# A change to a kernel

A Trainium2 kernel in Tile. Each change is traced through the code before it is run; then its result is given, and at the end why.

## The inputs

From the reference program:

~~~python
D_MODEL = 2048
BATCH = 1
SEQ = 512
DEPTH = 1
N_META = 16
CONV_W = D_MODEL // 2
N_CONV_GROUPS = 16
CONV_K = 3
RWKV_W = D_MODEL // 2
HEAD_N = 64
N_RWKV_HEADS = RWKV_W // HEAD_N
DECAY_LORA = 96
AAA_LORA = 96
GATE_LORA = 256
D_FF = 5632
FFN_K = 3
RMS_EPS = 1e-6
GN_EPS = 64e-5
DECAY_SCALE = math.exp(-0.5)
CONV_COLS = 3 * CONV_W
RWKV_COLS = 3 * RWKV_W + DECAY_LORA + AAA_LORA + GATE_LORA
IN_COLS = CONV_COLS + RWKV_COLS
kernel_name = "hymba_conv_rwkv7_hybrid_layer"
_drawn_inputs = setup_inputs
def setup_inputs(seed: int = 0) -> dict:
    key = jax.random.key(seed)
    ks = jax.random.split(key, 24)
    f32 = jnp.float32
    nrm = lambda k, shape, s: jax.random.normal(k, shape, f32) * s
    d = D_MODEL
    return {
        "x": nrm(ks[0], (BATCH, SEQ, d), 1.0),
        "meta_tokens": nrm(ks[1], (N_META, d), 1.0),
        "g_pre_mix": 1.0 + nrm(ks[2], (d,), 0.05),
        "w_in": nrm(ks[3], (d, IN_COLS), d ** -0.5),
        "conv_w": nrm(ks[4], (CONV_K, CONV_W), CONV_K ** -0.5),
        "mu_rwkv": jax.random.uniform(ks[5], (RWKV_COLS,), f32, 0.1, 0.9),
        "w_decay_up": nrm(ks[6], (DECAY_LORA, RWKV_W), 0.1 * DECAY_LORA ** -0.5),
        "w0": nrm(ks[7], (RWKV_W,), 0.5) - 0.5,
        "a_up": nrm(ks[8], (AAA_LORA, RWKV_W), 0.1 * AAA_LORA ** -0.5),
        "a0": nrm(ks[9], (RWKV_W,), 0.1),
        "g_up": nrm(ks[10], (GATE_LORA, RWKV_W), GATE_LORA ** -0.5),
        "k_k": 0.85 + nrm(ks[11], (RWKV_W,), 0.05),
        "k_a": 1.0 + nrm(ks[12], (RWKV_W,), 0.05),
        "r_k": nrm(ks[13], (N_RWKV_HEADS, HEAD_N), 0.1),
        "ln_x_w": 1.0 + nrm(ks[14], (RWKV_W,), 0.05),
        "ln_x_b": nrm(ks[15], (RWKV_W,), 0.02),
        "w_out": nrm(ks[16], (CONV_W + RWKV_W, d), (CONV_W + RWKV_W) ** -0.5),
        "g_post_mix": 1.0 + nrm(ks[17], (d,), 0.05),
        "g_pre_ffn": 1.0 + nrm(ks[18], (d,), 0.05),
        "w_gate_up": nrm(ks[19], (d, 2 * D_FF), d ** -0.5),
        "conv_ffn": nrm(ks[20], (FFN_K, D_FF), FFN_K ** -0.5),
        "w_down": nrm(ks[21], (D_FF, d), D_FF ** -0.5),
        "g_post_ffn": 1.0 + nrm(ks[22], (d,), 0.05),
    }
def setup_inputs(seed=0):
    import zlib
    import numpy as np
    out = dict(_drawn_inputs(seed))
    spreads = {}
    factors = {'w_decay_up': 8.0,
     'a_up': 3.415,
     'a0': 2.672,
     'k_k': 8.0,
     'ln_x_w': 3.116,
     'ln_x_b': 7.673}
    for name, (base, spread) in spreads.items():
        noise = np.random.default_rng([zlib.crc32(name.encode()), seed]).standard_normal(out[name].shape)
        drawn = base * np.exp(spread * noise) if base else spread * noise
        out[name] = __import__('jax').numpy.asarray(drawn.astype(out[name].dtype))
    for name, factor in factors.items():
        out[name] = (out[name] * factor).astype(out[name].dtype)
    return out
~~~

## The kernel

This version passes the check below.

~~~python
import math
import concourse.bass as bass
import concourse.tile as tile
from concourse import mybir
F32 = mybir.dt.float32
F32R = mybir.dt.float32r
AF = mybir.ActivationFunctionType
ALU = mybir.AluOpType
AX = mybir.AxisListType
PSUM = bass.MemoryType.PSUM
DRAM = bass.MemoryType.DRAM
D = 2048
SEQ = 512
META = 16
L = SEQ + META
KT = D // 128
CW = 1024
NP = 8
C = 32
NC = 17
LP = NC * C
T0 = META - 2
TY = L - T0
FF = 5632
NF = FF // 128
GF = 4
NG = NF // GF
EPS = 1e-6
GN_EPS = 64e-5
DS = math.exp(-0.5)
def mark(n):
    pass
COLS = {}
NCOL = 0
for _n, _w in (("g_pre", KT), ("mu", 28), ("w0", NP), ("a0", NP), ("k_k", NP), ("k_a", NP), ("r_k", NP),
               ("lnw", NP), ("lnb", NP), ("conv_w", 3 * NP), ("g_post", KT), ("g_ffn", KT),
               ("conv_ffn", 3 * NF), ("g_post_ffn", KT)):
    COLS[_n] = NCOL
    NCOL += _w
T_WD, T_AD, T_GD, T_K, T_R, T_V, T_CC, T_CH, T_CB = 0, 1, 2, 4, 12, 20, 28, 36, 44
NT_IN = 52
KORD = (0, 1, 2, 3, 4, 5, 6, 8, 9, 10, 11, 12, 13, 14, 15, 7)
HP = 2000
D1, D2, D3 = 1.3, 1.3, 1.3
LAG, LATE, RELAX = 8, 6, 0
XB, N1, N2, N3, N4 = 6, 10, 5, 12, 5
PD1, PD2, PD3 = 3.0, 17.0, 2.0
ND, SD, ID, FC, LD, PO = 8.0, 12.0, 50.0, 0.66, 4.5, 4.0
def hymba(tc, I, out, ysp=None):
    nc = tc.nc
    V, S, G, PE, SP = nc.vector, nc.scalar, nc.gpsimd, nc.tensor, nc.sync
    from contextlib import ExitStack
    ctx = ExitStack()
    cp = ctx.enter_context(tc.tile_pool(name="cp", bufs=1))
    ap = ctx.enter_context(tc.tile_pool(name="ap", bufs=1))
    wp = ctx.enter_context(tc.tile_pool(name="wp", bufs=2))
    mp = ctx.enter_context(tc.tile_pool(name="mp", bufs=2, space=PSUM))
    dp = ctx.enter_context(tc.tile_pool(name="dp", bufs=1, space=DRAM))
    par = cp.tile([128, NCOL], F32, name="par")
    SP.dma_start(par, I["par"])
    cst = cp.tile([128, 256 + 64 + 32 + LP], F32, name="cst")
    z0 = cp.tile([128, 1], F32, name="z0")
    V.memset(z0, 0.0)
    S.activation(out=z0, in_=z0, func=AF.Copy, scale=1.0)
    ones = cst[:, 0:128]
    blk = cst[:, 128:256]
    gmask = cst[:, 256:320]
    amask = cst[:, 320:352]
    smask = cst[:, 352:352 + LP]
    omu = cp.tile([128, 28 + NP], F32, name="omu")
    V.tensor_scalar(out=omu[:, :28], in0=par[:, COLS["mu"]:COLS["mu"] + 28], scalar1=-1.0, scalar2=1.0,
                    op0=ALU.mult, op1=ALU.add)
    V.tensor_scalar(out=omu[:, 28:], in0=par[:, COLS["k_a"]:COLS["k_a"] + NP], scalar1=-1.0, scalar2=1.0,
                    op0=ALU.mult, op1=ALU.add)
    def pc(n, i):
        return par[:, COLS[n] + i:COLS[n] + i + 1]
    if ysp is None:
        ysp = dp.tile([KT, 128, TY], F32, name="ysp")
    def wload(src, into=None):
        raw = wp.tile([128, 512], F32, name="raw", bufs=4)
        SP.dma_start(raw, src)
        hi, lo = into or (wp.tile([128, 512], F32R, name="whi"), wp.tile([128, 512], F32R, name="wlo"))
        S.copy(hi, raw)
        V.tensor_tensor(out=lo, in0=raw, in1=hi.bitcast(F32), op=ALU.subtract)
        return hi, lo
    def gemm(src, mov, spans, first=None, into=None, kept=None):
        for ku in range(KT // 4):
            if kept is not None:
                hi, lo = kept[ku]
            else:
                hi, lo = wload(src[ku], into and into[ku]) if ku or first is None else first
            for k4 in range(4):
                k = ku * 4 + k4
                ws = slice(k4 * 128, k4 * 128 + 128)
                xh, xl = mov[k]
                for pi, (w, x) in enumerate(((hi, xh), (hi, xl), (lo, xh))):
                    for o, a, b in spans:
                        PE.matmul(o, w[:, ws], x[:, a:b], start=(k == 0 and pi == 0),
                                  stop=(k == KT - 1 and pi == 2))
                yield
    def run(g):
        for _ in g:
            pass
    def split(x, hi, lo, scale=None):
        if scale is None:
            S.copy(hi, x)
            V.tensor_tensor(out=lo, in0=x, in1=hi.bitcast(F32), op=ALU.subtract)
        else:
            S.activation(out=hi, in_=x, func=AF.Copy, scale=scale)
            V.scalar_tensor_tensor(out=lo, in0=x, scalar=scale, in1=hi.bitcast(F32), op0=ALU.mult, op1=ALU.subtract)
    def a_tiles(k, n):
        hi = ap.tile([128, L], F32R, name=f"ahi{k}")
        lo = ap.tile([128, L], F32R, name=f"alo{k}")
        return hi[:, :n], lo[:, :n]
    def rsqrt_guess(m, r, q):
        S.activation(out=r, in_=m, func=AF.Abs_reciprocal_sqrt)
        S.activation(out=q, in_=r, func=AF.Square)
        V.tensor_tensor(out=q, in0=m, in1=q, op=ALU.mult)
    def rms(ss, r, m, q, psp, tag, pb=2):
        n = r.shape[-1]
        ps = psp.tile([128, 512], F32, name="psn", tag=tag, bufs=pb)[:, :n]
        for i, x in enumerate(ss):
            PE.matmul(ps, ones, x, start=(i == 0), stop=(i == len(ss) - 1))
        V.tensor_scalar(out=m, in0=ps, scalar1=1.0 / D, scalar2=EPS, op0=ALU.mult, op1=ALU.add)
        rsqrt_guess(m, r, q)
        V.tensor_scalar(out=q, in0=q, scalar1=-0.5, scalar2=1.5, op0=ALU.mult, op1=ALU.add)
        V.tensor_tensor(out=r, in0=r, in1=q, op=ALU.mult)
    HL = ((0, 264), (264, 528))
    HY = ((0, 258), (258, TY))
    with tc.tile_pool(name="p1", bufs=1) as p1, tc.tile_pool(name="aux", bufs=2, space=PSUM) as aux, \
            tc.tile_pool(name="st", bufs=2, space=PSUM) as stp, tc.manual_schedule(engines={mybir.EngineType.PE}):
        SUV = []
        for i in range(3):
            t = p1.tile([128, 2, 2, 64], F32, name=f"SUV{i}")
            G.memset(t, 0.0)
            SUV.append(t)
        AT = p1.tile([128, 2, NC, C], F32, name="AT")
        xs = []
        ss = []
        for k in range(KT):
            xr = p1.tile([128, LP], F32, name="krv"[k % 3], bufs=2)[:, :L]
            SP.dma_start(xr, I["xT"][k])
            if k == 2:
                SP.dma_start(cst, I["cst"])
            if k == 0:
                first = wload(I["w_in"][0][0])
            hi, lo = a_tiles(k, L)
            split(xr, hi, lo, pc("g_pre", k))
            xs.append((hi, lo))
            sq = p1.tile([128, LP], F32, name=("sg", "al", "t1", "t2", "t3", "Pi")[k if k < 2 else 2 + k % 4])[:, :L]
            S.activation(out=sq, in_=xr, func=AF.Square)
            if k < 2:
                ss.append(sq)
            else:
                (G, V)[k % 2].tensor_tensor(out=ss[k % 2], in0=ss[k % 2], in1=sq, op=ALU.add)
        norm1 = []
        def inproj(t, halves, into=None):
            ps = mp.tile([128, 2, 512], F32, name="mps")
            yield from gemm(I["w_in"][t], xs, [(ps[:, i, :b - a], a, b) for i, (a, b) in enumerate(halves)],
                            first if t == 0 else None, into)
            return ps
        def evac(ps, t0, o, halves):
            rstd = norm1[0]
            if halves[0][1] - halves[0][0] == halves[1][1] - halves[1][0]:
                n = halves[0][1] - halves[0][0]
                a = halves[0][0]
                V.tensor_tensor(out=o[:, a - t0:a - t0 + 2 * n].rearrange("p (a b) -> p a b", a=2),
                                in0=ps[:, :, :n], in1=rstd[:, a:a + 2 * n].rearrange("p (a b) -> p a b", a=2),
                                op=ALU.mult)
            else:
                for i, (a, b) in enumerate(halves):
                    V.tensor_tensor(out=o[:, a - t0:b - t0], in0=ps[:, i, :b - a], in1=rstd[:, a:b], op=ALU.mult)
        def shift(ps, mi, o):
            z = p1.tile([128, L], F32, name="z", bufs=2)
            evac(ps, 0, z, HL)
            zm = p1.tile([128, L + 1], F32, name="zm")
            G.memset(zm[:, 0:1], 0.0)
            S.activation(out=zm[:, 1:], in_=z, func=AF.Copy, scale=pc("mu", mi))
            V.scalar_tensor_tensor(out=o, in0=z, scalar=omu[:, mi:mi + 1], in1=zm[:, :L], op0=ALU.mult, op1=ALU.add)
        def shifted(t, o):
            shift((yield from inproj(t, HL)), t, o)
        def auxmm(terms, a, b):
            ps = aux.tile([128, 512], F32, name="aux")
            for i, (w, x) in enumerate(terms):
                PE.matmul(ps[:, :b - a], w, x[:, a:b], start=(i == 0), stop=(i == len(terms) - 1))
            return ps[:, :b - a]
        wa = p1.tile([128, 2, L], F32, name="tt")
        gd = p1.tile([128, 2, L], F32, name="bb")
        def lora_in(t):
            if t == T_WD:
                wad = p1.tile([128, 2, 2, NC, 64], F32R, name="XR", bufs=2).rearrange("p a b c d -> p (a b c d)")
                wd, ad = inproj(t, HL), inproj(T_AD, HL, [
                    (wad[:, 1024 * i:1024 * i + 512], wad[:, 1024 * i + 512:1024 * i + 1024]) for i in range(KT // 4)])
                for _ in range(KT):
                    next(wd)
                    yield
                    if _ >= LAG:
                        next(ad)
                        yield
                for _ in range(max(0, LAG - LATE)):
                    next(ad)
                    yield
                ps0 = yield from wd
                rstd = p1.tile([128, L], F32, name="rstd")
                m, q = p1.tile([128, LP], F32, name="t1"), p1.tile([128, LP], F32, name="t2")
                for a, b in HL:
                    rms([x[:, a:b] for x in ss], rstd[:, a:b], m[:, a:b], q[:, a:b], aux, "aux")
                norm1.append(rstd)
                shift(ps0, t, wa[:, 0])
                S.activation(out=wa[:, 0], in_=wa[:, 0], func=AF.Tanh)
                shift((yield from ad), T_AD, wa[:, 1])
            else:
                o = gd[:, t - T_GD]
                yield from shifted(t, o)
                S.activation(out=o, in_=o, func=AF.Sigmoid)
        lsp = [[dp.tile([128, L], F32, name=f"l{n}{P}") for n in range(4)] for P in range(NP)]
        def lora(P, n):
            lw = p1.tile([128, L], F32, name="lw")[:, :256]
            if n < 2:
                SP.dma_start(lw[:, :128], I["lora"][P, :, 128 * n:128 * n + 128])
            else:
                SP.dma_start(lw, I["lora"][P, :, 256:])
            o = p1.tile([128, L], F32, name="lo")
            for a, b in HL:
                if n < 2:
                    ps = auxmm([(lw[:, :128], wa[:, n])], a, b)
                    S.activation(out=o[:, a:b], in_=ps, func=AF.Sigmoid, bias=pc(("w0", "a0")[n], P))
                else:
                    ps = auxmm([(lw[:, :128], gd[:, 0]), (lw[:, 128:], gd[:, 1])], a, b)
                    S.copy(o[:, a:b], ps)
            SP.dma_start(lsp[P][n], o)
            yield (0.9 if n < 2 else 1.8), LD
        def chunked(x):
            return x.rearrange("p (c s) -> p c s", s=C)
        st = {}
        def rkv(P):
            for nm, T in (("k", T_K), ("r", T_R), ("v", T_V)):
                o = p1.tile([128, LP], F32, name=nm, bufs=2)
                G.memset(o[:, L:], 0.0)
                yield from shifted(T + P, o[:, :L])
                st[nm, P] = o
        def prep(P):
            s, p = P // 2, P % 2
            if p == 0:
                st["s", s] = (p1.tile([128, 2, 2, NC, 64], F32, name="XR", bufs=2),
                              p1.tile([128, 2, NC], F32, name="PC", bufs=2))
            XR, PC = st["s", s]
            k, r, v = st.pop(("k", P)), st.pop(("r", P)), st.pop(("v", P))
            sg = p1.tile([128, LP], F32, name="sg")
            G.memset(sg[:, L:], 0.0)
            SP.dma_start(sg[:, :L], lsp[P][0])
            al = p1.tile([128, LP], F32, name="al")
            G.memset(al[:, L:], 0.0)
            SP.dma_start(al[:, :L], lsp[P][1])
            cs = sg
            V.tensor_tensor_scan(out=cs, data0=smask, data1=sg, initial=0.0, op0=ALU.mult, op1=ALU.add)
            Pp = p1.tile([128, NC, C + 1], F32, name="PP")
            G.memset(Pp[:, :, 0:1], 1.0)
            S.activation(out=Pp[:, :, 1:], in_=chunked(cs), func=AF.Exp, scale=-DS)
            G.tensor_scalar(out=PC[:, p], in0=Pp[:, :, C], scalar1=1.0, scalar2=None, op0=ALU.mult)
            Pi = p1.tile([128, LP], F32, name="Pi")
            S.activation(out=Pi, in_=cs, func=AF.Exp, scale=DS)
            kk = p1.tile([128, LP], F32, name="kk")
            S.activation(out=kk, in_=k, func=AF.Copy, scale=pc("k_k", P))
            t1 = p1.tile([128, LP], F32, name="t1")
            t2 = p1.tile([128, LP], F32, name="t2")
            S.activation(out=t1, in_=kk, func=AF.Square)
            t3 = p1.tile([128, LP], F32, name="t3")
            yield 0, PD1
            for a, b in HL:
                ps = auxmm([(blk, t1)], a, b)
                V.tensor_scalar(out=t2[:, a:b], in0=ps, scalar1=1e-24, scalar2=None, op0=ALU.max)
            yield 0.9, PD2
            rsqrt_guess(t2[:, :L], t3[:, :L], t1[:, :L])
            V.scalar_tensor_tensor(out=t3[:, :L], in0=kk[:, :L], scalar=-0.5, in1=t3[:, :L], op0=ALU.mult,
                                   op1=ALU.mult)
            V.scalar_tensor_tensor(out=kk[:, :L], in0=t1[:, :L], scalar=-3.0, in1=t3[:, :L], op0=ALU.add,
                                   op1=ALU.mult)
            for h in range(2):
                q = slice(64 * h, 64 * h + 64)
                V.scalar_tensor_tensor(out=XR[q, h, p, :, :C], in0=chunked(kk[q]), scalar=-1.0,
                                       in1=Pp[q, :, :C], op0=ALU.mult, op1=ALU.mult)
                G.tensor_tensor(out=XR[q, h, p, :, C:], in0=chunked(r[q]), in1=Pp[q, :, 1:], op=ALU.mult)
            bk = p1.tile([128, NC, 64], F32, name="bk")
            G.tensor_tensor(out=kk, in0=kk, in1=al, op=ALU.mult)
            V.tensor_tensor(out=bk[:, :, C:], in0=chunked(kk), in1=chunked(Pi), op=ALU.mult)
            G.tensor_scalar(out=al, in0=al, scalar1=pc("k_a", P), scalar2=omu[:, 28 + P:29 + P], op0=ALU.mult,
                            op1=ALU.add)
            G.tensor_tensor(out=k, in0=k, in1=al, op=ALU.mult)
            V.tensor_tensor(out=bk[:, :, :C], in0=chunked(k), in1=chunked(Pi), op=ALU.mult)
            for c0 in range(0, NC, 8):
                n = min(8, NC - c0)
                ps = aux.tile([128, 8, 64], F32, name="aux")
                for c in range(c0, c0 + n):
                    for h in range(2):
                        q = slice(64 * h, 64 * h + 64)
                        o = slice(64 - 64 * h, 128 - 64 * h)
                        PE.matmul(ps[o, c - c0], bk[q, c], XR[q, h, p, c], start=True, stop=True)
                for h in range(2):
                    o = slice(96 - 64 * h, 128 - 64 * h)
                    V.tensor_tensor(out=AT[32 - 32 * h:64 - 32 * h, p, c0:c0 + n], in0=ps[o, :n, :C],
                                    in1=amask[o].unsqueeze(1).to_broadcast([32, n, C]), op=ALU.mult)
                    o = slice(64 - 64 * h, 128 - 64 * h)
                    V.tensor_tensor(out=XR[o, h, p, c0:c0 + n], in0=ps[o, :n],
                                    in1=gmask[o].unsqueeze(1).to_broadcast([64, n, 64]), op=ALU.mult)
                yield 0.05 * n * 2, PD3
            for h in range(2):
                q = slice(64 * h, 64 * h + 64)
                G.tensor_tensor(out=XR[q, h, p, 1:], in0=XR[q, h, p, 1:],
                                in1=PC[q, p, :NC - 1].unsqueeze(2).to_broadcast([64, NC - 1, 64]), op=ALU.mult)
            V.scalar_tensor_tensor(out=t1, in0=r, scalar=pc("r_k", P), in1=k, op0=ALU.mult, op1=ALU.mult)
            b_ = p1.tile([128, L], F32, name="lo")
            for a, b in HL:
                ps = auxmm([(blk, t1)], a, b)
                V.tensor_tensor(out=b_[:, a:b], in0=ps, in1=v[:, a:b], op=ALU.mult)
            SP.dma_start(lsp[P][3], b_)
            bt = p1.tile([128, NC, 2, C], F32, name="bt", bufs=2)
            V.transpose(bt.rearrange("p c j s -> p (c j s)"), bk.rearrange("p c j -> p (c j)"))
            vt = p1.tile([128, LP], F32, name="vt", bufs=2)
            V.transpose(vt, v)
            st["m", P] = bt, vt
            yield 0.9, 0
        CH = ((0, 9), (9, NC))
        def moves(s):
            BK = [p1.tile([128, 2, 9 - i, 64], F32, name=f"BK{i}") for i in range(2)]
            VT = [p1.tile([128, 9 - i, 64], F32, name=f"VT{i}") for i in range(2)]
            for i, (c0, c1) in enumerate(CH):
                for p in range(2):
                    bt, vt = st["m", 2 * s + p]
                    for q in range(4):
                        h, f = q // 2, (q % 2) * 32
                        r = slice(32 * q, 32 * q + 32)
                        for j in range(2):
                            o = 64 - 64 * h + 32 * j
                            S.copy(BK[i][o:o + 32, p, :c1 - c0, f:f + 32], bt[r, c0:c1, j])
                        o = 64 - 64 * h + 32 * p
                        S.copy(VT[i][o:o + 32, :c1 - c0, f:f + 32], chunked(vt[r])[:, c0:c1])
            return BK, VT
        def inverse(s):
            d1 = dp.tile([4 * NC, C, C], F32, name="d1", bufs=2)
            d2 = dp.tile([4 * NC, C, C], F32, name="d2", bufs=2)
            NQ = 4 * NC
            for h in range(2):
                SP.dma_start(d1[h * 2 * NC:(h + 1) * 2 * NC].rearrange("q s t -> s q t"),
                 AT[32 - 32 * h:64 - 32 * h].rearrange("s p c t -> s (p c) t"))
            bb = p1.tile([128, C, C], F32, name="bb")
            SP.dma_start(bb[:NQ], d1)
            tt = p1.tile([128, C, C], F32, name="tt")
            tm = p1.tile([128, (C - 1) * (C - 1)], F32, name="tm")
            G.memset(tt[:NQ], 0.0)
            G.memset(tt[:NQ].rearrange("q s c -> q (s c)")[:, 0:C * C:C + 1], 1.0)
            for j in range(C - 2, -1, -1):
                n = C - 1 - j
                m = tm[:NQ, :n * n].rearrange("q (c j) -> q c j", c=n)
                V.tensor_tensor(out=m, in0=tt[:NQ, j + 1:, j + 1:].rearrange("q j c -> q c j"),
                                in1=bb[:NQ, j, j + 1:].unsqueeze(1).to_broadcast([NQ, n, n]), op=ALU.mult)
                V.tensor_reduce(out=tt[:NQ, j, j + 1:], in_=m, axis=AX.X, op=ALU.add)
            SP.dma_start(d2, tt[:NQ])
            st["d2", s] = d2
            yield 0, ID
        def scan(s):
            XR, PC = st.pop(("s", s))
            BK, VT = moves(s)
            d2 = st.pop(("d2", s))
            for h in range(2):
                SP.dma_start(AT[96 - 32 * h:128 - 32 * h].rearrange("s p c t -> s (p c) t"),
                             d2[h * 2 * NC:(h + 1) * 2 * NC].rearrange("q s t -> s q t"))
            yield 0, SD
            yt = [p1.tile([128, L], F32, name="yt", bufs=4) for p in range(2)]
            for c in range(NC):
                cur, nxt = SUV[c % 3], SUV[(c + 1) % 3]
                for h in range(2):
                    o = 64 - 64 * h
                    for p in range(2):
                        G.tensor_scalar(out=cur[o:o + 32, h, p], in0=VT[c // 9][o + 32 * p:o + 32 * p + 32, c % 9], scalar1=1.0,
                                        scalar2=None, op0=ALU.mult)
                    if c == 0:
                        G.memset(cur[64 * h:64 * h + 64, h], 0.0)
                x0p = stp.tile([128, 2, 64], F32, name="st")
                for p in range(2):
                    for h in range(2):
                        PE.matmul(x0p[96 - 32 * h:128 - 32 * h, p], XR[:, h, p, c, :C], cur[:, h, p], start=True,
                                  stop=True)
                x0 = p1.tile([128, 2, 64], F32, name="x0", bufs=2)
                V.tensor_copy(x0[64:], x0p[64:])
                yield 0.2, D1
                up = stp.tile([128, 2, 64], F32, name="st")
                for p in range(2):
                    for h in range(2):
                        i = slice(96 - 32 * h, 128 - 32 * h)
                        PE.matmul(up[96 - 64 * h:128 - 64 * h, p], AT[i, p, c], x0[i, p], start=True, stop=True)
                S.copy(cur[96:128, 0], up[96:128])
                V.tensor_copy(cur[32:64, 1], up[32:64])
                yield 0.2, D2
                if c < NC - 1:
                    sp = stp.tile([128, 2, 64], F32, name="st")
                    for h in range(2):
                        q = slice(64 * h, 64 * h + 64)
                        o = slice(64 - 64 * h, 128 - 64 * h)
                        if c:
                            if not h:
                                s0 = p1.tile([128, 2, 64], F32, name="s0", bufs=2)
                            G.tensor_tensor(out=s0[q], in0=cur[q, h],
                                            in1=PC[q, :, c - 1].unsqueeze(2).to_broadcast([64, 2, 64]), op=ALU.mult)
                        for p in range(2):
                            PE.matmul(sp[q, p], BK[c // 9][o, p, c % 9], cur[o, h, p], start=True, stop=True)
                    for h in range(2):
                        q = slice(64 * h, 64 * h + 64)
                        if c:
                            V.tensor_tensor(out=nxt[q, h], in0=sp[q], in1=s0[q], op=ALU.add)
                        else:
                            V.tensor_copy(nxt[q, h], sp[q])
                yp = stp.tile([128, 2, C], F32, name="st")
                for p in range(2):
                    for h in range(2):
                        q = slice(64 * h, 64 * h + 64)
                        PE.matmul(yp[q, p], cur[:, h, p], XR[:, h, p, c, C:], start=True, stop=True)
                n = min(C, L - c * C)
                for p in range(2):
                    S.copy(yt[p][:, c * C:c * C + n], yp[:, p, :n])
                yield 0.75, D3
            for p in range(2):
                st["y", 2 * s + p] = yt[p]
        def norm(s):
            for p in range(2):
                P = 2 * s + p
                y = st.pop(("y", P))
                yc = p1.tile([128, LP], F32, name="sg")[:, :L]
                t1 = p1.tile([128, LP], F32, name="t1")
                t2 = p1.tile([128, LP], F32, name="t2")
                for a, b in HL:
                    ps = auxmm([(blk, y)], a, b)
                    V.scalar_tensor_tensor(out=yc[:, a:b], in0=ps, scalar=-1.0 / 64, in1=y[:, a:b], op0=ALU.mult,
                                           op1=ALU.add)
                S.activation(out=t1[:, :L], in_=yc, func=AF.Square)
                yield 0.9, ND
                t3 = p1.tile([128, LP], F32, name="t3")
                for a, b in HL:
                    ps = auxmm([(blk, t1)], a, b)
                    V.tensor_scalar(out=t2[:, a:b], in0=ps, scalar1=1.0 / 64, scalar2=GN_EPS, op0=ALU.mult,
                                    op1=ALU.add)
                yield 0.9, ND
                rsqrt_guess(t2[:, :L], t3[:, :L], t1[:, :L])
                V.scalar_tensor_tensor(out=t3[:, :L], in0=yc, scalar=-0.5, in1=t3[:, :L], op0=ALU.mult,
                                       op1=ALU.mult)
                V.scalar_tensor_tensor(out=yc, in0=t1[:, :L], scalar=-3.0, in1=t3[:, :L], op0=ALU.add, op1=ALU.mult)
                bv = p1.tile([128, L], F32, name="lw")
                SP.dma_start(bv, lsp[P][3])
                V.scalar_tensor_tensor(out=yc, in0=yc, scalar=pc("lnw", P), in1=bv, op0=ALU.mult,
                                       op1=ALU.add)
                g = p1.tile([128, L], F32, name="lw")
                SP.dma_start(g, lsp[P][2])
                if s < 3:
                    V.scalar_tensor_tensor(out=yc, in0=yc, scalar=pc("lnb", P), in1=g, op0=ALU.add, op1=ALU.mult)
                    SP.dma_start(ysp[NP + P], yc[:, T0:])
                else:
                    o = p1.tile([128, LP], F32, name="k", bufs=2)[:, T0:L]
                    V.scalar_tensor_tensor(out=o, in0=yc[:, T0:], scalar=pc("lnb", P), in1=g[:, T0:], op0=ALU.add,
                                           op1=ALU.mult)
                    ylast[NP + P] = o
        ylast = {}
        HC = ((T0 - 2, T0 - 2 + 258), (T0 + 256, L))
        def conv(j):
            zc = p1.tile([128, TY + 2], F32, name="zm")
            evac((yield from inproj(T_CC + j, HC)), T0 - 2, zc, HC)
            zh = p1.tile([128, TY + 2], F32, name="z", bufs=2)
            evac((yield from inproj(T_CH + j, HC)), T0 - 2, zh, HC)
            G.tensor_tensor(out=zc, in0=zc, in1=zh, op=ALU.mult)
            HB = ((T0, T0 + 258), (T0 + 258, L))
            ps = yield from inproj(T_CB + j, HB)
            u = p1.tile([128, TY], F32, name="lo")
            S.activation(out=u, in_=zc[:, 0:TY], func=AF.Copy, scale=pc("conv_w", j))
            for i in (1, 2):
                V.scalar_tensor_tensor(out=u, in0=zc[:, i:i + TY], scalar=pc("conv_w", i * NP + j), in1=u,
                                       op0=ALU.mult, op1=ALU.add)
            zb = p1.tile([128, TY], F32, name="z", bufs=2)
            evac(ps, T0, zb, HB)
            G.tensor_tensor(out=u, in0=u, in1=zb, op=ALU.mult)
            if j < NP - 1:
                SP.dma_start(ysp[j], u)
            else:
                ylast[j] = u
        done = {}
        lora_at = 0.0
        tasks = []
        def task(name, gen, after, rank):
            tasks.append([rank, name, gen, after, 0.0])
        for P in range(NP):
            s, p = P // 2, P % 2
            for n in range(3):
                task(("lora", P, n), lora(P, n), ([("lorain", 0)] if n < 2 else [("lorain", 2), ("lorain", 3)]), 3 + P / 10 + 2 * (n == 2))
            task(("prep", P), prep(P), [("rkv", P), ("lora", P, 0), ("lora", P, 1)] + ([("prep", P - 1)] if P else [])
                 + (([("begun", "inv", s - 1)] if RELAX else [("inv", s - 1)]) if s else []) + ([("scan", s - 2)] if s > 1 else [])
                 + ([("begun", "scan", s - 1)] if s and p else []), 1)
            if p:
                task(("inv", s), inverse(s), [("prep", P)] + [("lora", i, n) for i in range(NP) for n in range(3)], 0)
                task(("scan", s), scan(s), [("inv", s)] + ([("scan", s - 1)] + ([("norm", s - 2)] if s > 1 else []) if s else []), 0)
                task(("norm", s), norm(s), [("scan", s)], 2)
        rq = [(("rkv", P), rkv(P), [("prep", P - 2)] if P > 1 else []) for P in range(NP)]
        lq = [(("lorain", t), lora_in(t), []) for t in (0, 2, 3)]
        rq = lq[:1] + rq[:1] + lq[1:] + rq[1:]
        cq = [(("conv", j), conv(j), []) for j in range(NP)]
        fills = [rq, cq]
        now = 0.0
        cur = None
        held = None
        while tasks or any(fills) or cur:
            ready = [t for t in tasks if all(a in done for a in t[3])]
            for t in ready:
                t[4] = max([t[4]] + [done[a] for a in t[3]] + [lora_at] * (t[1][0] == "lora"))
            go = [t for t in ready if t[4] <= now and (t[1][0] not in ("prep", "norm") or held in (None, t[1]))]
            if go:
                t = min(go, key=lambda t: t[0])
                mark("%s%d" % t[1][:2])
                done[("begun",) + t[1]] = now
                if t[1][0] in ("prep", "norm"):
                    held = t[1]
                try:
                    with tc.high_priority(offset=HP):
                        cost, delay = next(t[2])
                    now += cost
                    t[4] = now + delay
                    if t[1][0] == "lora":
                        lora_at = t[4]
                except StopIteration:
                    tasks.remove(t)
                    done[t[1]] = now
                    if held == t[1]:
                        held = None
                continue
            if cur is None:
                for q in fills:
                    if q and all(a in done for a in q[0][2]):
                        cur = q.pop(0)
                        break
            if cur is None:
                now = max(now + 0.1, min(t[4] for t in ready))
                continue
            mark("%s%s" % (cur[0] + ("",))[:2])
            try:
                next(cur[1])
                now += FC
            except StopIteration:
                done[cur[0]] = now + PO
                cur = None
        mark("out")
        ys = []
        for i, k in enumerate(KORD):
            if k in ylast:
                yr = ylast[k]
            else:
                yr = p1.tile([128, LP], F32, name="rv"[i % 2], bufs=2)[:, :TY]
                SP.dma_start(yr, ysp[k])
            hi, lo = a_tiles(i, TY)
            split(yr, hi, lo)
            ys.append((hi, lo))
    with tc.tile_pool(name="p2", bufs=2) as p2, tc.tile_pool(name="ps2", bufs=1, space=PSUM) as ps2:
        h = p2.tile([128, KT, TY], F32, name="h", bufs=1)
        def squares(ss, x, m):
            n = x.shape[-1]
            sq = ss if m == 0 else p2.tile([128, TY], F32, name="sq")[:, :n]
            S.activation(out=sq, in_=x, func=AF.Square)
            if m:
                G.tensor_tensor(out=ss, in0=ss, in1=sq, op=ALU.add)
        def halves(name):
            return [p2.tile([128, b - a], F32, name=f"{name}{i}", bufs=1) for i, (a, b) in enumerate(HY)]
        def rms2(ss, r):
            n = r.shape[-1]
            m, q = (p2.tile([128, TY], F32, name="ta")[:, :n] for _ in range(2))
            rms([ss], r, m, q, ps2, "u")
        ss, r1, ss2, r2 = halves("ss"), halves("ra"), halves("sb"), halves("rb")
        hs = [a_tiles(m, TY) for m in range(KT)]
        def mixed(ps, m, i):
            a, b = HY[i]
            squares(ss[i], ps[:, i, :b - a], m)
            S.activation(out=h[:, m, a:b], in_=ps[:, i, :b - a], func=AF.Copy, scale=pc("g_post", m))
        def residual(i):
            a, b = HY[i]
            for m in range(KT):
                xr = p2.tile([128, 264], F32, name="xr", bufs=XB)[:, :b - a]
                SP.dma_start(xr, I["xT"][m, :, T0 + a:T0 + b])
                V.tensor_tensor(out=h[:, m, a:b], in0=h[:, m, a:b], in1=r1[i], op=ALU.mult)
                G.tensor_tensor(out=h[:, m, a:b], in0=h[:, m, a:b], in1=xr, op=ALU.add)
                split(h[:, m, a:b], hs[m][0][:, a:b], hs[m][1][:, a:b], pc("g_ffn", m))
            for m in range(KT):
                squares(ss2[i], h[:, m, a:b], m)
        def half(ps, i):
            a, b = HY[i]
            return [(ps[:, i, :b - a], a, b)]
        for m in range(KT - 2):
            ps = mp.tile([128, 2, 512], F32, name="mps")
            run(gemm(I["w_out"][m], ys, [half(ps, i)[0] for i in range(2)]))
            for i in range(2):
                mixed(ps, m, i)
        acc = p2.tile([128, KT, SEQ], F32R, name="acc", bufs=1)
        with tc.manual_schedule(engines={mybir.EngineType.PE}):
            last = []
            for m in range(KT - 2, KT):
                keep = [tuple(acc[:, ((m - KT + 2) * 4 + ku) * 2 + j] for j in range(2)) for ku in range(KT // 4)]
                ps = mp.tile([128, 2, 512], F32, name="mps")
                run(gemm(I["w_out"][m], ys, half(ps, 0), into=keep))
                mixed(ps, m, 0)
                last.append((ps, keep))
            n = 0
            for m, (ps, keep) in zip(range(KT - 2, KT), last):
                for _ in gemm(None, ys, half(ps, 1), kept=keep):
                    n += 1
                    if n == N1:
                        rms2(ss[0], r1[0])
                        residual(0)
                mixed(ps, m, 1)
            mark('ffn')
            ps = mp.tile([128, 2, 512], F32, name="mps")
            pu = ps2.tile([128, 512], F32, name="u", bufs=2)
            keep = [[(p2.tile([128, SEQ], F32R, name="hhi", bufs=8), p2.tile([128, SEQ], F32R, name="hlo", bufs=8))
                     for _ in range(KT // 4)] for _ in range(2)]
            for i, ((a, b), (c, d)) in enumerate(zip(HY, ((2, 258), (258, TY)))):
                gg = gemm(I["w_gate"][0], hs, half(ps, i), **{("into", "kept")[i]: keep[0]})
                gu = gemm(I["w_up"][0], hs, [(pu[:, c - 2:d - 2], c, d)], **{("into", "kept")[i]: keep[1]})
                for n, _ in enumerate(zip(gg, gu)):
                    if i == 0 and n == N2:
                        rms2(ss[1], r1[1])
                        residual(1)
                    if i == 1 and n == N3:
                        rms2(ss2[0], r2[0])
                run(gu)
        f0 = ps, pu
        hid = {}
        def gateup(f):
            if f:
                ps = mp.tile([128, 2, 512], F32, name="mps")
                pu = ps2.tile([128, 512], F32, name="u", bufs=2)
                run(gemm(I["w_gate"][f], hs, [half(ps, i)[0] for i in range(2)]))
            else:
                ps, pu = f0
                rms2(ss2[1], r2[1])
            zg = p2.tile([128, TY], F32, name="ta")
            for i, (a, b) in enumerate(HY):
                V.tensor_tensor(out=zg[:, a:b], in0=ps[:, i, :b - a], in1=r2[i], op=ALU.mult)
            u = p2.tile([128, SEQ], F32, name="sq")
            S.activation(out=u, in_=zg[:, 0:SEQ], func=AF.Copy, scale=pc("conv_ffn", f))
            for i in (1, 2):
                V.scalar_tensor_tensor(out=u, in0=zg[:, i:i + SEQ], scalar=pc("conv_ffn", i * NF + f), in1=u,
                                       op0=ALU.mult, op1=ALU.add)
            S.activation(out=u, in_=u, func=AF.Silu)
            for i, (a, b) in enumerate(((2, 258), (258, TY))):
                G.tensor_tensor(out=u[:, a - 2:b - 2], in0=u[:, a - 2:b - 2], in1=r2[i][:, 2 - 2 * i:], op=ALU.mult)
            if f:
                run(gemm(I["w_up"][f], hs, [(pu, 2, TY)]))
            V.tensor_tensor(out=u, in0=u, in1=pu, op=ALU.mult)
            hi = p2.tile([128, SEQ], F32R, name="hhi", bufs=8)
            lo = p2.tile([128, SEQ], F32R, name="hlo", bufs=8)
            split(u, hi, lo)
            hid[f] = (hi, lo)
        acc = p2.tile([128, KT, SEQ], F32, name="acc", bufs=1)
        def down(g, a, b, after, keep=None, kept=None):
            for m in range(KT):
                hi, lo = kept[m] if kept else wload(I["w_down"][g, m], keep and keep[m])
                pd = ps2.tile([128, 512], F32, name="d", bufs=2)[:, :b - a]
                for i in range(GF):
                    xh, xl = hid[g * GF + i]
                    ws = slice(i * 128, i * 128 + 128)
                    for pi, (w, x) in enumerate(((hi, xh), (hi, xl), (lo, xh))):
                        PE.matmul(pd, w[:, ws], x[:, a:b], start=(i == 0 and pi == 0), stop=(i == GF - 1 and pi == 2))
                if g == 0:
                    S.copy(acc[:, m, a:b], pd)
                else:
                    V.tensor_tensor(out=acc[:, m, a:b], in0=acc[:, m, a:b], in1=pd, op=ALU.add)
                after(m)
        for g in range(NG):
            for i in range(GF):
                gateup(g * GF + i)
            if g:
                down(g - 1, 0, SEQ, lambda m: None)
        mark('fin')
        HS = SEQ // 2
        keep = [a_tiles(m, SEQ) for m in range(KT)]
        ss3, r3 = halves("ss"), halves("ra")
        def square(i):
            a, b = i * HS, i * HS + HS
            def f(m):
                squares(ss3[i][:, :HS], acc[:, m, a:b], m)
                S.activation(out=acc[:, m, a:b], in_=acc[:, m, a:b], func=AF.Copy, scale=pc("g_post_ffn", m))
            return f
        def finish(i, m, n):
            a, b = i * HS, i * HS + HS
            o = acc[:, m:m + n, a:b]
            V.tensor_tensor(out=o, in0=o, in1=r3[i][:, :HS].unsqueeze(1).to_broadcast([128, n, HS]), op=ALU.mult)
            e = G if i and m % 8 == 6 else V
            e.tensor_tensor(out=o, in0=o, in1=h[:, m:m + n, 2 + a:2 + b], op=ALU.add)
        def store(i, m, n):
            a, b = i * HS, i * HS + HS
            SP.dma_start(out[m:m + n, :, a:b].rearrange("m p t -> p m t"), acc[:, m:m + n, a:b])
        with tc.manual_schedule(engines={mybir.EngineType.PE}):
            down(NG - 1, 0, HS, square(0), keep=keep)
            second = square(1)
            def after(m):
                second(m)
                if m == N4:
                    rms2(ss3[0][:, :HS], r3[0][:, :HS])
                if N4 < m <= N4 + 8:
                    finish(0, 2 * (m - N4 - 1), 2)
                    if (m - N4) % 2 == 0:
                        store(0, 2 * (m - N4 - 2), 4)
            down(NG - 1, HS, SEQ, after, kept=keep)
            rms2(ss3[1][:, :HS], r3[1][:, :HS])
            for m in range(0, KT, 2):
                finish(1, m, 2)
                store(1, m, 2)
    ctx.close()
def layout(np, inp):
    A = {k: np.asarray(v) for k, v in inp.items()}
    r = {}
    x = np.concatenate([A["meta_tokens"], A["x"][0]], axis=0)
    r["xT"] = x.T.reshape(KT, 128, L)
    def tiles(w):
        k, n = w.shape
        return w.reshape(k // 512, 4, 128, n // 128, 128).transpose(3, 0, 2, 1, 4).reshape(n // 128, k // 512, 128, 512)
    w = A["w_in"]
    o = 3 * CW
    def pad(a, n):
        return np.concatenate([a, np.zeros(a.shape[:-1] + (n - a.shape[-1],), a.dtype)], axis=-1)
    o3 = o + 3 * CW
    cols = [pad(w[:, o3:o3 + 96], 128), pad(w[:, o3 + 96:o3 + 192], 128), w[:, o3 + 192:o3 + 448],
            w[:, o + CW:o + 2 * CW], w[:, o:o + CW], w[:, o + 2 * CW:o + 3 * CW],
            w[:, CW:2 * CW], w[:, 2 * CW:3 * CW], w[:, :CW]]
    r["w_in"] = tiles(np.concatenate(cols, axis=1))
    r["w_out"] = tiles(A["w_out"].reshape(KT, 128, D)[list(KORD)].reshape(D, D))
    r["w_gate"] = tiles(A["w_gate_up"][:, :FF])
    r["w_up"] = tiles(A["w_gate_up"][:, FF:])
    r["w_down"] = A["w_down"].reshape(NG, GF, 128, KT, 128).transpose(0, 3, 2, 1, 4).reshape(NG, KT, 128, 512)
    def up(w):
        w = w.reshape(-1, NP, 128).transpose(1, 0, 2)
        return np.concatenate([w, np.zeros((NP, 128 - w.shape[1], 128), w.dtype)], axis=1)
    gup = A["g_up"].reshape(2, 128, NP, 128).transpose(2, 1, 0, 3).reshape(NP, 128, 256)
    r["lora"] = np.concatenate([up(A["w_decay_up"]), up(A["a_up"]), gup], axis=2)
    def col(v):
        return v.reshape(-1, 128).T
    mu = A["mu_rwkv"]
    mo = 3 * CW
    mus = [pad(mu[mo:mo + 96], 128), pad(mu[mo + 96:mo + 192], 128), mu[mo + 192:],
           mu[CW:2 * CW], mu[:CW], mu[2 * CW:3 * CW]]
    r["par"] = np.concatenate([col(v) for v in (
        A["g_pre_mix"], np.concatenate(mus), A["w0"], A["a0"], A["k_k"], A["k_a"], A["r_k"].reshape(-1), A["ln_x_w"],
        A["ln_x_b"], A["conv_w"].reshape(-1), A["g_post_mix"], A["g_pre_ffn"], A["conv_ffn"].reshape(-1),
        A["g_post_ffn"])], axis=1)
    f = np.float32
    pi = np.arange(128)[:, None]
    s = pi % 32
    t = np.arange(32)[None, :]
    isk = (pi // 32) % 2 == 0
    gm = np.concatenate([((s < t) & isk), s <= t], axis=1)
    am = s < t
    blk = (pi // 64) == (np.arange(128)[None, :] // 64)
    sm = np.broadcast_to((np.arange(LP) % C != 0)[None, :], (128, LP))
    r["cst"] = np.concatenate([np.ones((128, 128)), blk, gm, am, sm], axis=1).astype(f)
    return {k: np.ascontiguousarray(v) for k, v in r.items()}
def kernel(**inputs):
    import numpy as np
    import concourse.bacc as bacc
    from concourse.bass_utils import run_bass_kernel_spmd
    arrays = layout(np, inputs)
    nc = bacc.Bacc("TRN2", target_bir_lowering=False, num_devices=1, dynamic_dma_scratch_size=1024)
    I = {k: nc.dram_tensor(k + "_dram", v.shape, mybir.dt.from_np(v.dtype), kind="ExternalInput").ap()
         for k, v in arrays.items()}
    out = nc.dram_tensor("out_dram", (KT, 128, SEQ), F32, kind="ExternalOutput").ap()
    with tile.TileContext(nc, schedule_with_timeline_sim=True) as tc:
        hymba(tc, I, out)
    r = run_bass_kernel_spmd(nc, [{k + "_dram": v for k, v in arrays.items()}], core_ids=[0])
    got = np.asarray(r.results[0]["out_dram"])
    return np.ascontiguousarray(got.reshape(D, SEQ).T)[None]
~~~

## The check

Each version is built for the chip and then run in the instruction-level simulator with its race detector on. The run must end, and the outputs must be finite and agree with the reference within bounds. A version can fail by a data race, a semaphore race, a deadlock, NaN or inf, wrong values, a read of memory that it has not written, or a refusal by the build. The simulator fills memory that was never written with NaN and refuses most reads of bytes that still belong to an earlier tile. Tile gives a tile its slot at its first write; tiles of one tag take their slots in the order in which the code first writes them, while other ready work may be reordered; a deadlock over slots is found when the kernel is built.

## Change 1, to the kernel above

~~~diff
--- before.py
+++ after.py
@@ -564,10 +564,10 @@
                 G.tensor_tensor(out=ss, in0=ss, in1=sq, op=ALU.add)
         def halves(name):
             return [p2.tile([128, b - a], F32, name=f"{name}{i}", bufs=1) for i, (a, b) in enumerate(HY)]
-        def rms2(ss, r):
+        def rms2(ss, r, tag="d"):
             n = r.shape[-1]
             m, q = (p2.tile([128, TY], F32, name="ta")[:, :n] for _ in range(2))
-            rms([ss], r, m, q, ps2, "u")
+            rms([ss], r, m, q, ps2, tag)
         ss, r1, ss2, r2 = halves("ss"), halves("ra"), halves("sb"), halves("rb")
         hs = [a_tiles(m, TY) for m in range(KT)]
         def mixed(ps, m, i):
@@ -582,11 +582,15 @@
                 V.tensor_tensor(out=h[:, m, a:b], in0=h[:, m, a:b], in1=r1[i], op=ALU.mult)
                 G.tensor_tensor(out=h[:, m, a:b], in0=h[:, m, a:b], in1=xr, op=ALU.add)
                 split(h[:, m, a:b], hs[m][0][:, a:b], hs[m][1][:, a:b], pc("g_ffn", m))
-            for m in range(KT):
-                squares(ss2[i], h[:, m, a:b], m)
+                yield
         def half(ps, i):
             a, b = HY[i]
             return [(ps[:, i, :b - a], a, b)]
+        def ups():
+            return mp.tile([128, 2, 512], F32, name="mps"), ps2.tile([128, 512], F32, name="u", bufs=2)
+        def products(f, ps, pu):
+            yield from gemm(I["w_gate"][f], hs, [half(ps, i)[0] for i in range(2)])
+            yield from gemm(I["w_up"][f], hs, [(pu, 2, TY)])
         for m in range(KT - 2):
             ps = mp.tile([128, 2, 512], F32, name="mps")
             run(gemm(I["w_out"][m], ys, [half(ps, i)[0] for i in range(2)]))
@@ -602,38 +606,45 @@
                 mixed(ps, m, 0)
                 last.append((ps, keep))
             n = 0
+            res = iter(())
             for m, (ps, keep) in zip(range(KT - 2, KT), last):
                 for _ in gemm(None, ys, half(ps, 1), kept=keep):
                     n += 1
                     if n == N1:
                         rms2(ss[0], r1[0])
-                        residual(0)
+                        res = residual(0)
+                    if n % 2 == 0:
+                        next(res, None)
                 mixed(ps, m, 1)
+            run(res)
             mark('ffn')
-            ps = mp.tile([128, 2, 512], F32, name="mps")
-            pu = ps2.tile([128, 512], F32, name="u", bufs=2)
+            f0 = ups()
             keep = [[(p2.tile([128, SEQ], F32R, name="hhi", bufs=8), p2.tile([128, SEQ], F32R, name="hlo", bufs=8))
                      for _ in range(KT // 4)] for _ in range(2)]
+            res = iter(())
             for i, ((a, b), (c, d)) in enumerate(zip(HY, ((2, 258), (258, TY)))):
-                gg = gemm(I["w_gate"][0], hs, half(ps, i), **{("into", "kept")[i]: keep[0]})
-                gu = gemm(I["w_up"][0], hs, [(pu[:, c - 2:d - 2], c, d)], **{("into", "kept")[i]: keep[1]})
+                gg = gemm(I["w_gate"][0], hs, half(f0[0], i), **{("into", "kept")[i]: keep[0]})
+                gu = gemm(I["w_up"][0], hs, [(f0[1][:, c - 2:d - 2], c, d)], **{("into", "kept")[i]: keep[1]})
                 for n, _ in enumerate(zip(gg, gu)):
                     if i == 0 and n == N2:
                         rms2(ss[1], r1[1])
-                        residual(1)
-                    if i == 1 and n == N3:
-                        rms2(ss2[0], r2[0])
+                        res = residual(1)
+                    next(res, None)
                 run(gu)
-        f0 = ps, pu
+                run(res)
+            f1 = ups()
+            for n, _ in enumerate(products(1, *f1)):
+                if n < 2 * KT:
+                    i, m = n // KT, n % KT
+                    a, b = HY[i]
+                    squares(ss2[i], h[:, m, a:b], m)
+            for i in range(2):
+                rms2(ss2[i], r2[i])
         hid = {}
         def gateup(f):
-            if f:
-                ps = mp.tile([128, 2, 512], F32, name="mps")
-                pu = ps2.tile([128, 512], F32, name="u", bufs=2)
-                run(gemm(I["w_gate"][f], hs, [half(ps, i)[0] for i in range(2)]))
-            else:
-                ps, pu = f0
-                rms2(ss2[1], r2[1])
+            ps, pu = f0 if f == 0 else f1 if f == 1 else ups()
+            if f > 1:
+                run(products(f, ps, pu))
             zg = p2.tile([128, TY], F32, name="ta")
             for i, (a, b) in enumerate(HY):
                 V.tensor_tensor(out=zg[:, a:b], in0=ps[:, i, :b - a], in1=r2[i], op=ALU.mult)
@@ -645,8 +656,6 @@
             S.activation(out=u, in_=u, func=AF.Silu)
             for i, (a, b) in enumerate(((2, 258), (258, TY))):
                 G.tensor_tensor(out=u[:, a - 2:b - 2], in0=u[:, a - 2:b - 2], in1=r2[i][:, 2 - 2 * i:], op=ALU.mult)
-            if f:
-                run(gemm(I["w_up"][f], hs, [(pu, 2, TY)]))
             V.tensor_tensor(out=u, in0=u, in1=pu, op=ALU.mult)
             hi = p2.tile([128, SEQ], F32R, name="hhi", bufs=8)
             lo = p2.tile([128, SEQ], F32R, name="hlo", bufs=8)
@@ -697,13 +706,13 @@
             def after(m):
                 second(m)
                 if m == N4:
-                    rms2(ss3[0][:, :HS], r3[0][:, :HS])
+                    rms2(ss3[0][:, :HS], r3[0][:, :HS], "u")
                 if N4 < m <= N4 + 8:
                     finish(0, 2 * (m - N4 - 1), 2)
                     if (m - N4) % 2 == 0:
                         store(0, 2 * (m - N4 - 2), 4)
             down(NG - 1, HS, SEQ, after, kept=keep)
-            rms2(ss3[1][:, :HS], r3[1][:, :HS])
+            rms2(ss3[1][:, :HS], r3[1][:, :HS], "u")
             for m in range(0, KT, 2):
                 finish(1, m, 2)
                 store(1, m, 2)
~~~

### Trace

1. The hunks, in order.
 - `rms2` gains `tag="d"`: its PSUM tile moves from tag `u` to tag `d` of `ps2`.
 - `residual` becomes a generator with one `yield` per m, and its loop of `squares(ss2[i], ...)` is removed.
 - `ups()` allocates an `mps` and a `u` tile. `products(f, ps, pu)` yields through the gate and up gemms.
 - The last w_out gemms step `res` at even n, then call `run(res)`.
 - The ffn block uses `f0 = ups()`, steps `residual(1)`, allocates `f1 = ups()`, runs product 1 with squares between its steps, then runs both `rms2(ss2[i], r2[i])`.
 - `gateup` takes f0, f1 or new tiles. The up gemm moves ahead of the elementwise chain.
 - The two `ss3` calls pass `"u"` explicitly.

2. PSUM space. `mp` holds 2 slots of [128, 2, 512] fp32, which is 4 banks. `ps2` holds `u` with 2 banks and `d` with 2 banks. `rms` calls `psp.tile([128, 512], ..., tag=tag, bufs=pb)` with pb=2, the same shape and count as `pd` in `down`. The total is 8 banks of 2 KiB, so no tag or slot is added.

3. Slots of `d`. The tile order is rms ss[0], rms ss[1], rms ss2[0], rms ss2[1], then the `pd` tiles. The third tile takes the first one's bank, whose only reader is `V.tensor_scalar(out=m, in0=ps, ...)`. That reader depends only on its own matmul. The fourth follows the second in the same way, and the first `pd` comes after. No cycle arises.

4. Does the generator still do all of `residual(0)`? Each gemm yields 16 times, so n runs 1..32 over m=14 and 15. At n=10 the call `res = residual(0)` only creates the generator. The test `n % 2 == 0` then steps it at once, giving m=0. n=12 gives m=1, and n=32 gives m=11, which is 12 steps. `run(res)` does m=12..15. Before n=10, `next(res, None)` on `iter(())` returns None. All 16 groups are traced before `f0 = ups()`.

5. Inputs of `residual(0)`. h[:, 14, 0:258] and h[:, 15, 0:258] come from `mixed(ps, m, 0)` in the preceding loop, and r1[0] from the rms at n=10. `mixed(ps, 14, 1)` is now traced between residual steps, but it writes columns 258:514 of h and ss[1]. The residual touches columns 0:258. The regions are disjoint.

6. Could `hs` block PE? `hs[k]` shares tags `ahi{k}`/`alo{k}` (bufs=1) with `ys[k]`, and `split` is traced while `gemm(None, ys, half(ps, 1), kept=keep)` is still to read ys. hs[0] gets its slot only after the last ys[0] read, at k=0 of the m=15 second-half gemm. That gemm needs `kept` weights in `acc`, ys, and a `ps` already written. It needs no hs, no xr and no result of `mixed(14, 1)`. Even if an hs split sits on ScalarE ahead of `mixed(14, 1)`, PE can go on and release ys. The rms matmul in PE's fixed order needs ss[0], finished in the previous loop, and an empty `d` bank.

7. `f0` and its PSUM. The m=14 and m=15 tiles hold both `mps` slots. f0 takes the slot freed by `mixed(14, 1)`. For i=0 the gate writes ps[:, 0, :258] and up writes pu[:, 0:256] from hs columns 2:258. For i=1 they write ps[:, 1, :256] and pu[:, 256:512]. The second up group's `start=True` clears the bank's written-bits, but group 0 has ended by then. `zip(gg, gu)` gives 16 pairs, then gg ends and `run(gu)` closes gu. The Trainium skill's PSUM page says clearing affects bits and not data, so the first half survives. Interleaved gg and gu use different banks.

8. Are the hs columns for i=1 written before they are read? In i=0, n counts 0..15. At n=10 the generator is made and stepped, so n=10..15 do m=0..5. The added `run(res)` sits inside the i loop after `run(gu)`, so m=6..15 are traced before i=1 starts. gemm i=1 at k=0 reads hs[0][:, 258:514], written at n=10. At k=15 it reads hs[15], written by `run(res)`. With `run(res)` there, no read precedes its write. At i=1 the exhausted generator returns None.

9. Do the PE matmuls of i=0 wait for anything later in PE's order? The rms matmul at n=10 needs ss[1], complete after `mixed(15, 1)`, whose PE input is earlier. i=1 needs hs half 1, produced by VectorE, GpSimd and ScalarE from h, r1[1] and the xr DMAs. The six xr slots are freed by the GpSimd add, which does not depend on hs slots. No later PE instruction feeds an earlier one.

10. f1. `ups()` takes the other `mps` slot, freed by `mixed(15, 1)`, and the second `u` bank, which no rms tile occupies now. That matters: f0's and f1's `pu` both stay live until gateup(0) and gateup(1), so an rms on `u` here would have waited for code after it. The default tag `"d"` prevents that.

11. Moved squares. `products(1)` yields 32 times, n=0..31. `i, m = n // KT, n % KT` gives (0,0) at 0, (0,15) at 15, (1,0) at 16 and (1,15) at 31. m=0 writes ss2[i] directly and the others add through `sq`, so all 32 pieces are covered. h is already the residual sum. The widths 258 and 256 match `halves("sb")`. Each `rms2(ss2[i], r2[i])` follows and writes r2 before gateup(0) reads it. Nothing still reads r2 from the removed places.

12. SBUF tags in this stretch. `keep` takes all 8 `hhi` and 8 `hlo` slots, last read by the i=1 gemms. Product 1 passes no `into`, so it uses `whi`/`wlo`. hid[0] is written later, when the keep tiles are free. `ta` (2 slots) serves m and q of each rms and then zg, in code order. `sq` serves the squares and then `u`. All earlier holders can finish without later ones.

13. gateup trips. f=0 reads f0 and f=1 reads f1, with no repeated gemm. f=2 calls `ups()`. Its `mps` waits for f0's zg reads, and its `u` waits for `V.tensor_tensor(out=u, in0=u, in1=pu, ...)` of f=0. Both are traced earlier and depend on r2, done by then. f=43 behaves alike. Gate and up weights keep the order gate f, up f, so the `raw`/`whi`/`wlo` order is as before. Moving up ahead of the chain changes no value: u = silu(conv(gate·r2))·r2·up in both forms. The 8 `hhi` slots hold hid 4..7 beside 0..3 when down(0) runs, and gateup(8) comes after down(0).

14. The end. In the last manual block `down` cycles both `d` banks. `rms2(..., "u")` takes `u` banks whose gateup readers come earlier. `r3 = halves("ra")` reuses the r1 tags, whose readers are the residuals, all traced. `ss3` reuses `ss0`/`ss1`, likewise done.

15. Legality. GpSimd is given only SBUF (ss, sq, h, xr, u, r2), and PSUM reads stay on VectorE and ScalarE. Names resolve: `f0` and `f1` exist before gateup is called, and `ups` names its tiles explicitly, so the tags hold. No new operand form appears.

16. Weighing. The riskiest new situation is two `pu` tiles live across two rms calls in PE's fixed order. It closes on `def rms2(ss, r, tag="d")`. The next is the i=1 read of hs, closed by `run(res)` inside the i loop. Product coverage, squares coverage and slot order all hold. The forecast is that the version passes, with a residual risk in slot scheduling.

Verdict before the run: it passes the check (chance of passing: 92 in 100).

### Result

The version passed the check.

## Why change 1 passed

A near version deadlocked:

~~~text
DeadlockException: Deadlock detected!
Tile psn_14020 (needed by I-14021, InstMatmult from kernel.py::123) is waiting for a slot of tag 'u' of pool 'ps2' (bufs=2); all of that tag's slots are held by u_13385, u_13733.
Tile mps_14070 (needed by I-14078, InstMatmult from kernel.py::98) is waiting for a slot of tag 'mps' (without tag= or offset=, a tile's tag is its name) of pool 'mp' (bufs=2); all of that tag's slots are held by mps_13384, mps_13732.
Tile whi_14134 (needed by I-14136, InstTensorCopy from kernel.py::83) is waiting for a slot of tag 'whi' (without tag= or offset=, a tile's tag is its name) of pool 'wp' (bufs=2); all of that tag's slots are held by whi_14074, whi_14104.
[cut]
~~~

From that version to this one:

~~~diff
--- before.py
+++ after.py
@@ -565,8 +565,8 @@
         def halves(name):
             return [p2.tile([128, b - a], F32, name=f"{name}{i}", bufs=1) for i, (a, b) in enumerate(HY)]
-        def rms2(ss, r):
+        def rms2(ss, r, tag="d"):
             n = r.shape[-1]
             m, q = (p2.tile([128, TY], F32, name="ta")[:, :n] for _ in range(2))
-            rms([ss], r, m, q, ps2, "u")
+            rms([ss], r, m, q, ps2, tag)
         ss, r1, ss2, r2 = halves("ss"), halves("ra"), halves("sb"), halves("rb")
         hs = [a_tiles(m, TY) for m in range(KT)]
@@ -707,5 +707,5 @@
                 second(m)
                 if m == N4:
-                    rms2(ss3[0][:, :HS], r3[0][:, :HS])
+                    rms2(ss3[0][:, :HS], r3[0][:, :HS], "u")
                 if N4 < m <= N4 + 8:
                     finish(0, 2 * (m - N4 - 1), 2)
@@ -713,5 +713,5 @@
                         store(0, 2 * (m - N4 - 2), 4)
             down(NG - 1, HS, SEQ, after, kept=keep)
-            rms2(ss3[1][:, :HS], r3[1][:, :HS])
+            rms2(ss3[1][:, :HS], r3[1][:, :HS], "u")
             for m in range(0, KT, 2):
                 finish(1, m, 2)
~~~

The tightest place is the end of the manual PE block. `f0 = ups()` and `f1 = ups()` leave both `u` slots of `ps2` held by `pu` tiles. Each is released only after its last reader, `V.tensor_tensor(out=u, in0=u, in1=pu, op=ALU.mult)` in `gateup(0)` and `gateup(1)`. That chain first needs `r2`, which `rms2(ss2[i], r2[i])` writes from a new PSUM tile.

With that tile on tag `u`, the rms waits for a `pu`, the `pu` for its reader, and the reader for `r2`. The near version's message shows this: `psn_14020` waits for tag `u`, held by `u_13385` and `u_13733`. `mps_14070` waits behind `mps_13384` and `mps_13732`, whose gate reads also need `r2`; the `whi` wait is likely a consequence of the stalled products.

`def rms2(ss, r, tag="d")` with `rms([ss], r, m, q, ps2, tag)` breaks the circle. No `down` tile is live yet, and each earlier `psn` tile on `d` is freed by its own `V.tensor_scalar`. The two `ss3` calls pass `"u"`, whose `gateup` readers are finished by then; whether they needed it is not run.

The kernel before the change survived on tag `u` because only `f0`'s `pu` was live, leaving one slot. The rule comes from the message and the stated Tile slot behaviour: a tile waits until a slot of its tag is released.

On a chip. No chip run of this version is shown, and a pass in the simulator leaves that open.

The trace in hindsight. The forecast was right. Step 10 decided it: both `pu` tiles are live across the two `ss2` rms calls, and `tag="d"` avoids a wait on code that comes later. Step 3 supplied the other half, that the `d` slots recycle without `r2`. Step 8 misread N2, which is 5 and not 10: `residual(1)` is made and stepped at n=5, so n=5..15 do m=0..10 and `run(res)` does m=11..15. The same wrong n=10 stands in step 9 for the rms matmul. Neither slip changes the conclusion, because `run(res)` still completes the writes before i=1. The pass settles the doubts over the 12 interleaved plus 4 drained steps of `residual(0)`, the 11 plus 5 of `residual(1)`, and the 32 squares inside `products(1)`. It also settles, for this build, the scheduling risk left open in step 16. No step rested on left-out lines.

To carry over. When a change keeps one more tile of a tag live across a calculation, check whether that calculation allocates from the same tag and whether the holders' last readers need its result.
